# A change to a kernel

A Trainium2 kernel in Tile. Each change is traced through the code before it is run; then its result is given, and at the end why.

## The inputs

From the reference program:

~~~python
D_MODEL = 1024
BATCH = 1
SEQ = 512
DEPTH = 1
D_MIX = D_MODEL
D_ATTN = D_MIX // 2
D_LRU = D_MIX - D_ATTN
HEAD_DIM = 64
N_ATTN_HEADS = D_ATTN // HEAD_DIM
N_LRU_BLOCKS = 8
LRU_BLOCK = D_LRU // N_LRU_BLOCKS
CONV_WIDTH = 4
LRU_C = 8.0
Q_BLOCK = 128
N_GROUPS = 4
EXPERTS_PER_GROUP = 4
N_EXPERTS = N_GROUPS * EXPERTS_PER_GROUP
TOP_K_IN_GROUP = 2
D_EXPERT = D_MODEL // 2
LN_EPS = 1e-5
RMS_EPS = 1e-6
NEG_INF = -1e30
DEEPNORM_ALPHA = (2.0 * DEPTH) ** 0.25
DEEPNORM_BETA = (8.0 * DEPTH) ** -0.25
D_IN = 3 * D_ATTN + N_ATTN_HEADS + 2 * D_LRU
kernel_name = "fox_rglru_hmoe_adaln_deepnorm_block"
_first_inputs = setup_inputs
_narrow_inputs = setup_inputs
~~~

The reference program's inputs, by name, type and shape:

~~~text
x: float32 [1, 512, 1024]
c: float32 [1, 1024]
w_ada: float32 [1, 1024, 6144]
b_ada: float32 [1, 6144]
w_in: float32 [1, 1024, 2568]
b_f: float32 [1, 8]
conv_w: float32 [1, 4, 512]
conv_b: float32 [1, 512]
w_rg: float32 [1, 8, 64, 64]
b_rg: float32 [1, 512]
w_ig: float32 [1, 8, 64, 64]
b_ig: float32 [1, 512]
lru_lambda: float32 [1, 512]
g_attn: float32 [1, 512]
g_lru: float32 [1, 512]
w_out: float32 [1, 1024, 1024]
ln1_g: float32 [1, 1024]
ln1_b: float32 [1, 1024]
w_grp: float32 [1, 1024, 4]
b_grp: float32 [1, 4]
w_exp: float32 [1, 1024, 16]
b_exp: float32 [1, 16]
w_e_gate: float32 [1, 16, 1024, 512]
w_e_up: float32 [1, 16, 1024, 512]
w_e_down: float32 [1, 16, 512, 1024]
ln2_g: float32 [1, 1024]
ln2_b: float32 [1, 1024]
~~~

## The kernel

This version passes the check below. Parts that the changes do not touch are left out, as marked.

~~~python
from contextlib import ExitStack
import concourse.bass as bass
import concourse.tile as tile
from concourse import mybir
from concourse._compat import with_exitstack
from concourse.masks import make_identity
F32 = mybir.dt.float32
F32R = mybir.dt.float32r
BF = mybir.dt.bfloat16
I32 = mybir.dt.int32
AF = mybir.ActivationFunctionType
OP = mybir.AluOpType
AX = mybir.AxisListType
PSUM = bass.MemoryType.PSUM
DRAM = bass.MemoryType.DRAM
ET = mybir.EngineType
S = 512
D = 1024
NT = 4
NH = 8
NE = 16
DE = 512
NST = 2
CAPS = [128] * NST + [192, 160, 128, 112, 96, 96, 80, 80] + [64] * 6
XCAP = 64
SEQ = [0, 1, 10, 2, 4, 11, 3, 5, 12, 6, 7, 13, 8, 9, 14, 15]
NSLOT = 32
LOV = (1672,)
NPRE_ = 3
PG = (1,)
ALPHA = 2.0 ** 0.25
BIG = 8192
MAN = {ET.SP, ET.PE}
def TAIL(d):
    S, N, T, PV, oh, oe, L, SS, RT, RE, RL, UM, UMv, UA, UAv, SX = (d[k] for k in ("S_", "N_", "T_", "PV_", "oh", "oe", "L", "SS", "RT", "RE", "RL", "UM", "UMv", "UA", "UAv", "SX"))
    open_e3, ada11, ada2, ahead, pre_split, st = (d[k] for k in ("open_e3", "ada11", "ada2", "ahead", "pre_split", "st"))
    return [
        S[9], oh(3, 0), T[8], N[9], PV[7], oe(3, 0),
        S[10], oh(3, 1), T[9], N[10], PV[8], oe(3, 1), SS[2],
        oh(2, 0), L[3][0], T[10], PV[9], oe(2, 0), ada11,
        oh(2, 1), L[3][1], PV[10], SS[1], oe(2, 1), open_e3,
        oh(1, 0), L[3][2], L[2][0], SS[0], oe(1, 0), L[3][3], L[2][1], oh(1, 1), RT[3], oe(1, 1),
        RE[3], L[2][2], L[1][0], oh(0, 0), UM[3], RL[3], L[2][3], oe(0, 0), L[1][1], oh(0, 1), RT[2], RE[2],
        oe(0, 1), L[0][0], L[1][2], UA[3], L[0][1], RL[2], SX[3], UMv[2], L[0][2], L[1][3], UA[2], RT[1], RE[1],
        L[0][3], RT[0], RE[0], RL[1], UMv[1], UA[1], UM[0], SX[2], SX[1], ahead(3), ada2(11), UA[0],
        pre_split(0), pre_split(1), RL[0], SX[0],
    ]
@with_exitstack
def block_kernel(ctx, tc, x, c, w_ada, b_ada, w_in, b_f, conv_w, conv_b, w_rg, b_rg, w_ig, b_ig,
                 lru_lambda, g_attn, g_lru, w_out, ln1_g, ln1_b, w_grp, b_grp, w_exp, b_exp,
                 w_e_gate, w_e_up, w_e_down, ln2_g, ln2_b, out, dbg=None):
    nc = tc.nc
    V, A, G, T, SP = nc.vector, nc.scalar, nc.gpsimd, nc.tensor, nc.sync
    dbg = dbg or {}
    cnt = [0]
    def mark(n):
        if "_marks" in dbg:
            dbg["_marks"].append((nc.next_id(), n))
    def nm(p):
        cnt[0] += 1
        return f"{p}{cnt[0]}"
    cp = ctx.enter_context(tc.tile_pool(name="cp", bufs=1))
    tp = ctx.enter_context(tc.tile_pool(name="tp", bufs=10))
    sp_ = ctx.enter_context(tc.tile_pool(name="sp", bufs=4))
    pp = ctx.enter_context(tc.tile_pool(name="pp", bufs=8, space=PSUM))
    dp = ctx.enter_context(tc.tile_pool(name="dp", bufs=1, space=DRAM))
    ctx.enter_context(tc.manual_schedule(engines=MAN))
    def const(shape, dt, name):
        return cp.tile(shape, dt, name=name)
    def t2k(shape, dt=F32, name="t2k"):
        return tp.tile(shape, dt, tag="t2k", name=nm(name))
    def sm(shape, dt=F32, name="sm"):
        return sp_.tile(shape, dt, tag=name, name=nm(name))
    def ps(shape=(128, 512), dt=F32):
        return pp.tile(list(shape), dt, tag="ps", name=nm("ps"))
    def split(hi, lo, src):
        A.copy(hi, src)
        V.tensor_sub(lo, src, hi.bitcast(F32))
    def mm3(o, l, r, start, stop):
        T.matmul(o, l[0], r[0], start=start, stop=False)
        T.matmul(o, l[0], r[1], start=False, stop=False)
        T.matmul(o, l[1], r[0], start=False, stop=stop)
    def bcast_row(dram_row, n):
        return bass.AP(tensor=dram_row.tensor, offset=dram_row.offset, ap=[[0, 128], [1, n]])
    mark('constants')
    ident = const([128, 128], F32, "ident")
    make_identity(nc, ident)
    utri = t2k([128, 128], name="utri")
    G.memset(utri, 1.0)
    G.affine_select(utri, utri, pattern=[[1, 128]], compare_op=OP.is_gt, fill=0.0, base=0, channel_multiplier=-1)
    utrib = const([128, 128], BF, "utrib")
    V.tensor_copy(utrib, utri)
    onesb = const([128, 128], BF, "onesb")
    G.memset(onesb, 1.0)
    ones1 = const([128, 1], F32, "ones1")
    G.memset(ones1, 1.0)
    nhalf = const([128, 4], F32, "nhalf")
    G.memset(nhalf, -0.5)
    selp = const([128, 8], F32, "selp")
    V.tensor_add(selp, ident[:, 0:8], ident[:, 32:40])
    V.tensor_add(selp, selp, ident[:, 64:72])
    V.tensor_add(selp, selp, ident[:, 96:104])
    s4 = const([128, 1], F32, "s4")
    V.tensor_reduce(s4, ident[:, 0:97:32], axis=AX.X, op=OP.add)
    s5 = const([128, 128], F32, "s5")
    V.tensor_add(s5, s4.to_broadcast([128, 128]), ident[:, 1:2].to_broadcast([128, 128]))
    iota1 = t2k([128, 128], name="iota1")
    G.iota(iota1, pattern=[[1, 128]], base=1, channel_multiplier=0, allow_small_or_imprecise_dtypes=True)
    iota1b = const([128, 128], BF, "iota1b")
    V.tensor_copy(iota1b, iota1)
    cidx = const([128, NT, 2], BF, "cidx")
    G.iota(cidx[:, :, 0], pattern=[[0, NT]], base=0, channel_multiplier=1, allow_small_or_imprecise_dtypes=True)
    G.iota(cidx[:, :, 1], pattern=[[128, NT]], base=-BIG, channel_multiplier=0, allow_small_or_imprecise_dtypes=True)
    desc4 = const([128, 4], F32, "desc4")
    G.iota(desc4, pattern=[[-1, 4]], base=4, channel_multiplier=0, allow_small_or_imprecise_dtypes=True)
    desc16 = const([128, 16], F32, "desc16")
    G.iota(desc16, pattern=[[-1, 16]], base=16, channel_multiplier=0, allow_small_or_imprecise_dtypes=True)
    eio = const([128, 16], F32, "eio")
    G.iota(eio, pattern=[[1, 16]], base=0, channel_multiplier=0, allow_small_or_imprecise_dtypes=True)
    half = const([128, 1], F32, "half")
    V.tensor_single_scalar(half, ident[:, 0:1], 0.0, op=OP.mult)
    V.tensor_scalar(half[64:128], half[64:128], 1.0, None, op0=OP.add)
    keyb = const([128, 16], F32, "keyb")
    V.tensor_scalar(keyb, eio, -1.0, None, op0=OP.mult)
    for e in range(NST):
        V.tensor_scalar(keyb[:, e:e + 1], keyb[:, e:e + 1], 1e6 * (NST - e), None, op0=OP.add)
    NC_ = (S - min(CAPS)) // XCAP
    thr = const([128, 16, NC_], F32, "thr")
    p_ = 0
    while p_ < 16:
        n_ = 1
        while p_ + n_ < 16 and CAPS[p_ + n_] == CAPS[p_]:
            n_ += 1
        G.iota(thr[:, p_:p_ + n_, :], pattern=[[0, n_], [XCAP, NC_]], base=CAPS[p_], channel_multiplier=0,
               allow_small_or_imprecise_dtypes=True)
        p_ += n_
    mark('small parameters')
    c8 = t2k([8, 128], name="c8")
    SP.dma_start(c8, c.rearrange("o (k p) -> (o k) p", p=128))
    v64 = t2k([80, 128], name="v64")
    G.memset(v64[0:8], 0.0)
    A.dma_start(v64[8:24], b_ada[0, 0:2048].rearrange("(k p) -> k p", p=128))
    A.dma_start(v64[64:80], b_ada[0, 3072:5120].rearrange("(k p) -> k p", p=128))
    for r0, src in ((40, conv_b), (44, b_rg), (48, b_ig), (52, lru_lambda), (56, g_attn), (60, g_lru)):
        A.dma_start(v64[r0:r0 + 4], src.rearrange("o (k p) -> (o k) p", p=128))
# ... lines 146 to 151 left out
    ph = tc.alloc_tile_pool(name="ph", bufs=1, side="left")
    def m4(shape, dt, name="m4"):
        return ph.tile(shape, dt, tag="m4", bufs=6, name=nm(name))
    mh = [m4([128, 2, S], F32R, "mh") for _ in range(2)]
    ml = [m4([128, 2, S], F32R, "ml") for _ in range(2)]
    psel = tc.alloc_tile_pool(name="psel", bufs=1, side="left")
    identr = psel.tile([128, 128], F32R, name="identr")
# ... lines 159 to 162 left out
    mnegr = psel.tile([128, 128], F32R, name="mnegr")
    V.tensor_copy(mnegr, mneg)
    p0 = tc.alloc_tile_pool(name="p0", bufs=1, side="left")
    xt0 = [p0.tile([128, D], F32, name=f"x0{t}") for t in range(NT)]
    for t in range(NT):
        SP.dma_start(xt0[t], x[0, t * 128:(t + 1) * 128, :])
    rw = tc.alloc_tile_pool(name="rw", bufs=1, side="right")
    r1 = tc.alloc_tile_pool(name="r1", bufs=1, side="right")
    uh = r1.tile([128, 8, S], F32R, name="uh")
    ul = r1.tile([128, 8, S], F32R, name="ul")
    pz = tc.alloc_tile_pool(name="pz", bufs=1, side="right")
    NRW, NHL = 5, 4
    RAW = (rw, "raw", NRW)
    ring = [RAW] * NRW
    def raw(shape, name="raw", src=None):
        if src is None:
            src = ring[0]
            ring.append(ring.pop(0))
        pool, tag, n = src
        return pool.tile(shape, F32, tag=tag, bufs=n, name=nm(name))
    def hilo(shape):
        return (rw.tile(shape, F32R, tag="whi", bufs=NHL, name=nm("whi")),
                rw.tile(shape, F32R, tag="wlo", bufs=NHL, name=nm("wlo")))
# ... lines 186 to 198 left out
    hi_.__exit__(None, None, None)
    def ada_load(j, src=None):
        ws = []
        for kh in range(4):
            w = raw([128, 2, 512], "wa", src)
            SP.dma_start(w, w_ada[0, kh * 256:(kh + 1) * 256, j * 512:(j + 1) * 512].rearrange("(k p) n -> p k n", p=128))
            ws.append(w)
        return ws
    def ada_part(ws):
        mark("ada_part"+"-".join(str(z) for z in ()))
        p = ps()
        for k in range(8):
            kk = k % 4
            T.matmul(p[32 * kk:32 * kk + 32, :], cb[:, k, :], ws[k // 2][:, k % 2, :], start=k < 4, stop=k >= 4)
        part = t2k([128, 512], F32, "part")
        A.copy(part, p)
        return part
# ... lines 216 to 220 left out
    def ada_T(j, part):
        p = ps()
        for b in range(4):
            T.matmul(p[:, b:b + 1], part[:, b * 128:(b + 1) * 128], s4, start=True, stop=True)
        o, b0, dst, shift = (j % 2) * 4, *{0: (8, shT, True), 1: (16, sc1T, False), 3: (64, shfT, True), 4: (72, scfT, False)}[j // 2]
        if shift:
            V.tensor_add(dst[:, o:o + 4], p[:, 0:4], vt[:, b0 + o:b0 + o + 4])
        else:
            V.scalar_tensor_tensor(dst[:, o:o + 4], p[:, 0:4], 1.0, vt[:, b0 + o:b0 + o + 4], op0=OP.add, op1=OP.add)
    def rsqrt(dst, src, n=1):
        G.tensor_tensor(dst, src, nhalf[:, 0:n], op=OP.pow)
    def ln_stats(src):
        st = sm([128, 2, 6], name="st")
        for h in range(2):
            V.bn_stats(st[:, h, :], src[:, h * 512:(h + 1) * 512])
        mv = sm([128, 2], name="mv")
        V.bn_aggr(mv, st)
        ve = sm([128, 1], name="ve")
        V.tensor_scalar(ve, mv[:, 1:2], 1e-5, None, op0=OP.add)
        rs = sm([128, 1], name="rs")
        rsqrt(rs, ve)
        return mv[:, 0:1], rs
    mark('u = LN(x) * (1 + sc) +')
    xnT = p0.tile([128, 8, S], F32, name="xnT")
    def lnx(t):
        mark("lnx"+"-".join(str(z) for z in (t,)))
        mu, rs = ln_stats(xt0[t])
        V.tensor_scalar(xt0[t], xt0[t], mu, rs, op0=OP.subtract, op1=OP.mult)
        for g in range(2):
            p = ps([128, 4, 128])
            for b in range(4):
                T.transpose(p[:, b, :], xt0[t][:, (g * 4 + b) * 128:(g * 4 + b + 1) * 128], ident)
            (A.copy if g else V.tensor_copy)(xnT[:, g * 4:g * 4 + 4, t * 128:(t + 1) * 128], p)
    def win_load(c0):
        mark("win_load"+"-".join(str(z) for z in ()))
        r = raw([128, 8, 128], "wi")
        SP.dma_start(r, w_in[0, :, c0:c0 + 128].rearrange("(k p) n -> p k n", p=128))
        hl = hilo([128, 8, 128])
        A.copy(hl[0], r)
        (V if c0 in LOV else G if 1536 <= c0 else V).tensor_sub(hl[1], r, hl[0].bitcast(F32))
        return hl
# ... lines 262 to 266 left out
    def w_ahead():
        if len(whl) < len(wseq):
            whl.append(win_load(wseq[len(whl)]))
    pn = [0]
    def next_w():
        hl = whl[pn[0]]
        pn[0] += 1
        return hl
    u = (uh, ul)
    NPRE = NPRE_
    def u_half(g):
        for k in range(g * 4, g * 4 + 4):
            V.tensor_scalar(xnT[:, k, :], xnT[:, k, :], sc1T[:, k:k + 1], shT[:, k:k + 1], op0=OP.mult, op1=OP.add)
            A.copy(uh[:, k, :], xnT[:, k, :])
            (G if k in (5, 7) else V).tensor_sub(ul[:, k, :], xnT[:, k, :], uh[:, k, :].bitcast(F32))
    pre = []
    wf = p0.tile([128, 8, 32], F32, name="wf")
    A.dma_start(wf, w_in[0, :, 1536:1568].rearrange("(k p) n -> p k n", p=128))
    pfq = ps()
    def f_half(g):
        for k in range(4):
            T.matmul(pfq[32 * k:32 * k + 32, :], wf[:, g * 4 + k, :], xnT[:, g * 4 + k, :], start=g == 0, stop=g == 1)
    def proj_half(n, g):
        if g == 0:
            pre.append(ps())
        for k in range(g * 4, g * 4 + 4):
            mm3(pre[n], [w[:, k, :] for w in whl[n]], [w[:, k, :] for w in u], k == 0, k == 7)
    ws2 = ada_load(2, (pz, "pz", 4))
    ws0 = ada_load(0, RAW)
    w_ahead()
    ws3 = ada_load(3, (pz, "pz", 4))
    w_ahead()
    ws1 = ada_load(1, RAW)
    w_ahead()
    bdr = []
    for wsrc in (w_rg, w_ig):
# ... lines 303 to 307 left out
        bdr.append(r)
    part = ada_part(ws2)
    lnx(0)
    pst = ps()
# ... lines 312 to 316 left out
    lnx(3)
    part = ada_part(ws0)
    ada_T(0, part)
    u_half(0)
    f_half(0)
    proj_half(0, 0)
    ada_T(3, ada_part(ws3))
    ada_T(1, ada_part(ws1))
    u_half(1)
    for n in range(1, NPRE):
# ... lines 327 to 364 left out
    def proj():
        mark("proj"+"-".join(str(z) for z in ()))
        n = pn[0]
        hl = next_w()
        w_ahead()
        if n < NPRE:
            proj_half(n, 1)
            return pre[n]
        p = ps()
        for k in range(8):
            mm3(p, [w[:, k, :] for w in hl], [w[:, k, :] for w in u], k == 0, k == 7)
        return p
    rows = {}
    def ada_row1(j, src=None):
        part = ada_part(ada_load(j, src))
        G.dma_start(part[1:2, :], b_ada[0:1, j * 512:(j + 1) * 512])
        return part
    def ada_row2(j, part):
        mark("ada_row2"+"-".join(str(z) for z in (j,)))
        p = ps()
        T.matmul(p, s5, part, start=True, stop=True)
        o = slice((j % 2) * 512, (j % 2) * 512 + 512)
        if j < 6:
            V.tensor_scalar(gtm[:, o], p, 1.0, None, op0=OP.add)
        else:
            A.activation(gtf[:, o], p, AF.Identity, bias=1.0)
    gtm = psel.tile([128, D], F32, name="gtm")
    gtf = const([128, D], F32, "gtf")
    mark('fgate')
    sel = psel.tile([128, NH, 128], F32R, name="sel")
    V.tensor_copy(sel, selp.unsqueeze(2).to_broadcast([128, NH, 128]))
    ncum = psel.tile([128, S], F32R, name="ncum")
# ... lines 397 to 402 left out
    pl = tc.alloc_tile_pool(name="pl", bufs=1, side="left", reuse_waits="tile")
    bd = []
    def split_bd():
        for g, r in enumerate(bdr):
            hl = (pl.tile([128, 4, 128], F32R, name=f"bdh{g}"), pl.tile([128, 4, 128], F32R, name=f"bdl{g}"))
            split(hl[0], hl[1], r)
            bd.append(hl)
    la = pl.tile([128, 4, S], F32, name="la")
    lb = pl.tile([128, 4, S], F32, name="lb")
    lx = pl.tile([128, 4, S], F32, name="lx")
    def lru_conv(i, p):
        mark("lru_conv"+"-".join(str(z) for z in (i,)))
        xb = pl.tile([128, 3 + S], F32, tag="xb", bufs=2, name=nm("xb"))
# ... lines 416 to 432 left out
        A.activation(tr, pr, AF.Tanh, bias=hbr[:, i:i + 1], scale=0.5)
        ti = t2k([128, S], name="ti")
        A.activation(ti, pi, AF.Tanh, bias=hbr[:, 4 + i:5 + i], scale=0.5)
# ... lines 436 to 447 left out
        A.activation(fa, fa, AF.Ln, bias=1.0)
# ... lines 449 to 467 left out
    f_chain()
    parts = {}
    for i in range(2, 4):
        pg.append(proj())
        parts[2 + i] = ada_row1(2 + i)
    for i in range(4):
        A.activation(lb[:, i, :], lb[:, i, :], AF.Sqrt, scale=0.25)
# ... lines 475 to 485 left out
    def lru_ss():
        mark("lru_ss"+"-".join(str(z) for z in ()))
        for i in range(1, 4):
            G.tensor_add(lb[:, 0, :], lb[:, 0, :], lb[:, i, :])
        ssL = ps([128, 4])
        for t in range(NT):
            T.matmul(ssL[:, t:t + 1], lb[:, 0, t * 128:(t + 1) * 128], ones1, start=True, stop=True)
        V.tensor_scalar(rL, ssL, 1.0 / 512, 1e-6, op0=OP.mult, op1=OP.add)
        for t in range(NT):
            rsqrt(rL[:, t:t + 1], rL[:, t:t + 1])
# ... lines 496 to 498 left out
    def v_trans(g, vt_):
        mark("v_trans"+"-".join(str(z) for z in (g,)))
        p = ps([128, NT, 128])
        for t in range(NT):
            T.transpose(p[:, t, :], vt_[:, t * 128:(t + 1) * 128], ident)
        o = slice(g * 128, g * 128 + 128)
        split(vv[0][:, :, o], vv[1][:, :, o], p)
    for g in range(4):
        p = proj()
        if g == 1:
            lru_ss()
            pl.release()
            pa = tc.alloc_tile_pool(name="pa", bufs=1, side="left", reuse_waits="tile")
            vv = [pa.tile([128, NT, 512], F32R, name=f"v{j}") for j in range(2)]
# ... lines 513 to 517 left out
        if g < 2:
            ada_row2(4 + g, parts[4 + g])
        parts[6 + g] = ada_part(ada_load(6 + g))
        if g >= 2:
            ada_T(4 + g, parts[4 + g])
    qk = {}
    def qk_evac(i, n, p):
        mark("qk_evac"+"-".join(str(z) for z in (i,)))
        hl = [pa.tile([128, S], F32R, name=nm("qk")) for j in range(2)]
        if n == 0:
            A.mul(hl[0], p, 0.125)
            V.scalar_tensor_tensor(hl[1], p, 0.125, hl[0].bitcast(F32), op0=OP.mult, op1=OP.subtract)
        else:
            A.copy(hl[0], p)
            V.tensor_sub(hl[1], p, hl[0].bitcast(F32))
        qk[i, n] = hl
    qk_evac(0, 0, proj())
    v_trans(3, vT[3])
    ada_T(8, parts[8])
    qk_evac(0, 1, proj())
    ada_T(9, parts[9])
    scsh = dp.tile([2, D], F32, name="scsh")
    pst = ps()
    T.transpose(pst[0:16, 0:128], sfT, ident)
    sfr = t2k([16, 128], name="sfr")
    A.copy(sfr, pst[0:16, 0:128])
    G.dma_start(scsh.rearrange("a (k p) -> (a k) p", p=128), sfr)
    SP.dma_start(wr[:, :, 0:4], w_grp[0].rearrange("(k p) n -> p k n", p=128))
    SP.dma_start(wr[:, :, 4:20], w_exp[0].rearrange("(k p) n -> p k n", p=128))
    SP.dma_start(brow[:, 0:4], bcast_row(b_grp, 4))
    SP.dma_start(brow[:, 4:20], bcast_row(b_exp, 16))
    def fold_router():
        p = ps([128, 20])
        for k in range(8):
            T.matmul(p, shfT[:, k:k + 1].to_broadcast([128, 128]), wr[:, k, :], start=k == 0, stop=k == 7)
        V.tensor_add(brow, brow, p)
        V.tensor_mul(wr, wr, scfT.unsqueeze(2).to_broadcast([128, 8, 20]))
    st = {}
    def proj_chunks(i, n):
        def go(c):
            def f_():
                mark("proj_chunks"+"-".join(str(z) for z in (i,n,)))
                if c == 0:
                    st["hl"] = next_w()
                    w_ahead()
                    st["p"] = ps()
                hl, p = st["hl"], st["p"]
                for k in (2 * c, 2 * c + 1):
                    mm3(p, [w[:, k, :] for w in hl], [w[:, k, :] for w in u], k == 0, k == 7)
                if c == 3:
                    qk_evac(i, n, p)
            return f_
        return [go(c) for c in range(4)]
    def wo_raw(k):
        mark("wo_raw"+"-".join(str(z) for z in ()))
        r = raw([128, D], "wo", RAW)
        SP.dma_start(r, w_out[0, k * 128:(k + 1) * 128, :])
        (V if k % 2 else G).tensor_mul(r, r, gtm)
        return r
    def wo_fold(r, gcol):
        mark("wo_fold"+"-".join(str(z) for z in ()))
        hl = hilo([128, D])
        g = vt[:, gcol:gcol + 1]
        A.mul(hl[0], r, g)
        V.scalar_tensor_tensor(hl[1], r, g, hl[0].bitcast(F32), op0=OP.mult, op1=OP.subtract)
        return hl
    def load_wo(n, k0):
        def f_():
            st[n] = [wo_raw(k0 + k) for k in range(4)]
        return f_
    def fold_wo(n, gcol, ks):
        def f_():
            for k in ks:
                st[n][k] = wo_fold(st[n][k], gcol + k)
        return f_
    def open_e1():
        r1.release()
        st["e1"] = tc.alloc_tile_pool(name="e1", bufs=1, side="right", reuse_waits="tile")
        st["er"] = (st["e1"], "er", NE1)
        st["xt"] = [raw([128, D], "xt", st["er"]) for t in range(NT)]
        for t in range(NT):
            SP.dma_start(st["xt"][t], x[0, t * 128:(t + 1) * 128, :])
    def x_alpha(t):
        def f_():
            A.mul(X(t), X(t), ALPHA)
        return f_
    def X(t):
        return st["xt"][t]
    def lru_out(t, h):
        def f_():
            mark("lru_out"+"-".join(str(z) for z in (t,h,)))
            p = ps()
            for k in range(4):
                mm3(p, [m[k // 2][:, k % 2, t * 128:(t + 1) * 128] for m in (mh, ml)],
                    [w[:, h * 512:(h + 1) * 512] for w in st["woL"][k]], k == 0, k == 3)
            xs = X(t)[:, h * 512:(h + 1) * 512]
            return lambda: V.scalar_tensor_tensor(xs, p, rL[:, t:t + 1], xs, op0=OP.mult, op1=OP.add)
        return f_
    def ada1(j):
        def f_():
            parts[j] = ada_row1(j, st["er"])
        return f_
    def ada2(j):
        return lambda: ada_row2(j, parts[j])
    def load_rows():
        for n_, src in (("g1", ln1_g), ("b1", ln1_b), ("scf", scsh[1:2, :]), ("shf", scsh[0:1, :])):
            rowt[n_] = raw([128, D], n_, st["er"])
            SP.dma_start(rowt[n_], bcast_row(src, D))
    rowt = {}
    mark('expert weights')
    NE1, NE3, NE2 = 8, 8, 4
    wq = {}
    def e_src(e):
        for w in (w_e_gate, w_e_up):
            for g in range(4):
                if isinstance(e, int):
                    yield [128, 2, DE], w[0, e, g * 256:(g + 1) * 256, :].rearrange("(k p) n -> p k n", p=128)
                else:
                    yield [128, 2, DE], w[0, bass.ds(e, 1), g * 256:(g + 1) * 256, :].rearrange("o (k p) n -> p (o k) n", p=128)
        for g in range(4):
            if isinstance(e, int):
                yield [128, D], w_e_down[0, e, g * 128:(g + 1) * 128, :]
            else:
                yield [128, D], w_e_down[0, bass.ds(e, 1), g * 128:(g + 1) * 128, :].rearrange("o p n -> p (o n)")
    def e_split(r, eng=None):
        hl = hilo(list(r.shape))
        A.copy(hl[0], r)
        (eng or V).tensor_sub(hl[1], r, hl[0].bitcast(F32))
        return hl
    def e_load(e, n0=0, n1=12):
        mark("e_load"+"-".join(str(z) for z in ()))
        ws = []
        for shape, src in list(e_src(e))[n0:n1]:
            r = raw(shape, "er")
            SP.dma_start(r, src)
            ws.append(r)
        return ws
    mark('attention')
    u2d = dp.tile([S, D], F32, name="u2d")
    x2d = dp.tile([S, D], F32, name="x2d")
    lg = const([128, NT, 20], F32, "lg")
    rA = const([128, 4], F32, "rA")
    sqs, ats, prs, pts = {}, {}, {}, {}
    def n_pairs(qi):
        return (4, 2, 1, 1)[qi]
    def att_S(qi, i):
        mark("att_S"+"-".join(str(z) for z in (qi,i,)))
        ke, npr = (qi + 1) * 128, n_pairs(qi)
        qs = slice(qi * 128, ke)
        nmx = sm([128, 2, 4], name="nmx")
        ss = sm([128, 2, 4], name="ss")
        pr = [t2k([128, npr, ke], name="pr") for _ in range(2)]
        lg_ = [ps([128, npr, ke]) for _ in range(2)]
        for n in range(npr):
            for j in range(2):
                b = 64 * j
                o = lg_[j][:, n, :]
                ql = [q[b:b + 64, qs] for q in qk[i + n, 0]]
                kl = [k[b:b + 64, 0:ke] for k in qk[i + n, 1]]
                T.matmul(o, sel[b:b + 64, 2 * (i + n) + j, :], ncum[b:b + 64, 0:ke], start=True, stop=False)
                T.matmul(o, ql[0], kl[0], start=False, stop=False)
                T.matmul(o, ql[0], kl[1], start=False, stop=False)
                T.matmul(o, ql[1], kl[0], start=False, stop=False)
                T.matmul(lg_[j][:, n, qs], identr, mnegr, start=False, stop=True)
        for j in range(2):
            V.tensor_reduce(nmx[:, j, 0:npr], lg_[j], axis=AX.X, op=OP.max, negate=True)
        for n in range(npr):
            for j in range(2):
                A.activation(pr[j][:, n, :], lg_[j][:, n, :], AF.Exp, bias=nmx[:, j, n:n + 1], accum_out=ss[:, j, n:n + 1])
        prs[qi, i] = pr, ss
    def att_N(qi, i):
        mark("att_N"+"-".join(str(z) for z in (qi,i,)))
        pr, ss = prs[qi, i]
        rc = sm([128, 2, 4], name="rcs")
        npr = n_pairs(qi)
        V.reciprocal(rc[:, :, 0:npr], ss[:, :, 0:npr])
        for n in range(npr):
            for j in range(2):
                V.tensor_scalar(pr[j][:, n, :], pr[j][:, n, :], rc[:, j, n:n + 1], None, op0=OP.mult)
    def att_T(qi, i):
        mark("att_T"+"-".join(str(z) for z in (qi,i,)))
        pr = prs.pop((qi, i))[0]
        pts[qi, i] = []
        cols = [[(pr[j][:, q, :], kb) for j in range(2)] for q in range(n_pairs(qi)) for kb in range(qi + 1)]
        for k0 in range(0, len(cols), 2):
            cs = cols[k0:k0 + 2]
            p = ps([128, 2, 2, 128])
            for n, c in enumerate(cs):
                for j, (src, kb) in enumerate(c):
                    T.transpose(p[:, n, j, :], src[:, kb * 128:(kb + 1) * 128], ident)
            hl = [t2k([128, 2, 2, 128], F32R, "pt") for _ in range(2)]
            split(hl[0][:, 0:len(cs)], hl[1][:, 0:len(cs)], p[:, 0:len(cs)])
            pts[qi, i].append(hl)
    def att_PV(qi, i):
        mark("att_PV"+"-".join(str(z) for z in (qi,i,)))
        if i == 0:
            ats[qi] = m4([128, 2, 4, 128], F32R, "at")
            sqs[qi] = t2k([128, 4, 128], name="sq")
        npr = n_pairs(qi)
# ... lines 717 to 735 left out
    def att_ss(qi):
        mark("att_ss"+"-".join(str(z) for z in (qi,)))
        asq = ps([128, 1])
        for k in range(4):
            T.matmul(asq, sqs[qi][:, k, :], ones1, start=k == 0, stop=k == 3)
        V.tensor_scalar(rA[:, qi:qi + 1], asq, 1.0 / 512, 1e-6, op0=OP.mult, op1=OP.add)
        rsqrt(rA[:, qi:qi + 1], rA[:, qi:qi + 1])
# ... lines 743 to 750 left out
        A.activation(jk, src, AF.Square, bias=nmu, accum_out=vs)
# ... lines 752 to 756 left out
    def out_half(qi, h):
        def f_():
            mark("out_half"+"-".join(str(z) for z in (qi,h,)))
            p = ps()
            for k in range(4):
                mm3(p, (ats[qi][:, 0, k, :], ats[qi][:, 1, k, :]), [w[:, h * 512:(h + 1) * 512] for w in st["woA"][k]], k == 0, k == 3)
            xs = X(qi)[:, h * 512:(h + 1) * 512]
            osum[qi, h] = sm([128, 1], name=f"xsum{h}")
            return lambda: V.scalar_tensor_tensor(xs, p, rA[:, qi:qi + 1], xs, op0=OP.mult, op1=OP.add, accum_out=osum[qi, h])
        return f_
    def ln_sum(sums):
        nmu = sm([128, 1], name="nmu1")
        V.tensor_scalar(nmu, sums[0], sums[1], -1.0 / D, op0=OP.add, op1=OP.mult)
        return nmu
    def ln_sq(src, nmu):
        jk = t2k([128, D], BF, "jk")
        vs = sm([128, 1], name="vs1")
        A.activation(jk, src, AF.Square, bias=nmu, accum_out=vs)
        return vs
    def ln_rs(vs):
        rs = sm([128, 1], name="rs1")
        G.tensor_scalar(vs, vs, 1.0 / D, 1e-5, op0=OP.mult, op1=OP.add)
        rsqrt(rs, vs)
        return rs
    def out_ln(qi):
        mark("out_ln"+"-".join(str(z) for z in (qi,)))
        hs = [slice(h * 512, h * 512 + 512) for h in range(2)]
        d = {}
        def s1():
            nmu = ln_sum([osum[qi, 0], osum[qi, 1]])
            d["vs"] = ln_sq(X(qi), nmu)
            d["tmp"] = [t2k([128, 512], name="xg1") for _ in hs]
            for h, o in enumerate(hs):
                V.scalar_tensor_tensor(d["tmp"][h], X(qi)[:, o], nmu, rowt["g1"][:, o], op0=OP.add, op1=OP.mult)
            d["rs"] = ln_rs(d["vs"])
        def s2():
            d["s"] = [sm([128, 1], name=f"x1sum{h}") for h in range(2)]
            for h, o in enumerate(hs):
                V.scalar_tensor_tensor(X(qi)[:, o], d["tmp"][h], d["rs"], rowt["b1"][:, o], op0=OP.mult, op1=OP.add, accum_out=d["s"][h])
            if "x1" in dbg:
                G.dma_start(dbg["x1"][qi * 128:(qi + 1) * 128, :], X(qi))
        def s3():
            nmu = ln_sum(d["s"])
            d["vs"] = ln_sq(X(qi), nmu)
            d["rs"], d["nmu"] = ln_rs(d["vs"]), nmu
        def s4():
            u2s[qi] = m4([128, D], F32, "u2")
            for o in hs:
                V.tensor_scalar(u2s[qi][:, o], X(qi)[:, o], d["nmu"], d["rs"], op0=OP.add, op1=OP.mult)
        return [s1, s2, s3, s4]
    u2Ts = {}
    def route_T(qi):
        mark("route_T"+"-".join(str(z) for z in (qi,)))
        u2Ts[qi] = [ps([128, 4, 128]) for _ in range(2)]
        for b in range(8):
            T.transpose(u2Ts[qi][b // 4][:, b % 4, :], u2s[qi][:, b * 128:(b + 1) * 128], ident)
    def route_E(qi):
        for g in range(2):
            t = t2k([128, 4, 128], name="u2T")
            (V.tensor_copy if g and not qi else A.copy)(t, u2Ts[qi][g])
            u2Ts[qi][g] = t
    u2o = {}
    def u2_mul(qi, eng=None, dst=None):
        u2o[qi] = u2s[qi] if dst is None else dst
        (eng or G).tensor_mul(u2o[qi], u2s[qi], rowt["scf"])
    def u2_add(qi, eng=None):
        (eng or G).tensor_add(u2o[qi], u2o[qi], rowt["shf"])
        G.dma_start(u2d[qi * 128:(qi + 1) * 128, :], u2o[qi])
    def store_x(qi):
        A.mul(X(qi), X(qi), ALPHA)
        A.dma_start(x2d[qi * 128:(qi + 1) * 128, :], X(qi))
    ecol = const([16, 1], F32, "ecol")
    keybT = const([16, 1], F32, "keybT")
    def order_consts():
        G.iota(ecol, pattern=[[0, 1]], base=0, channel_multiplier=1, allow_small_or_imprecise_dtypes=True)
        G.tensor_scalar(keybT, ecol, -1.0, float(NST), op0=OP.mult, op1=OP.add)
        G.tensor_scalar(keybT, keybT, 0.0, 1e6, op0=OP.max, op1=OP.mult)
        G.tensor_sub(keybT, keybT, ecol)
    def route_L(qi):
        mark("route_L"+"-".join(str(z) for z in (qi,)))
        def f_():
            pl = ps([128, 20])
            for k in range(8):
                T.matmul(pl, u2Ts[qi][k // 4][:, k % 4, :], wr[:, k, :], start=k == 0, stop=k == 7)
            V.tensor_add(lg[:, qi, :], pl, brow)
        return f_
    queue = [(SEQ[0], k) for k in range(8)]
    for n, p in enumerate(SEQ):
        queue += [(q, k) for q in SEQ[n + 1:n + 2] for k in range(8)] + [(p, k) for k in range(8, 12)]
    eid = {p: p for p in range(NST)}
    def load_next(n=1):
        for _ in range(n):
            p, k = queue.pop(0)
            if p not in eid:
                eid[p] = SP.value_load(st["ordi"][0:1, p:p + 1], min_val=0, max_val=NE - 1)
            wq.setdefault(p, []).extend(e_load(eid[p], k, k + 1))
    def ahead(n):
        return lambda: load_next(n)
    def none():
        pass
    def ada11_load():
        st["w11"] = ada_load(11, RAW)
    def ada11():
        parts[11] = ada_part(st["w11"])
        A.dma_start(parts[11][1:2, :], b_ada[0:1, 11 * 512:12 * 512])
    L = {t: out_ln(t) for t in range(NT)}
    SS = [lambda t=t: att_ss(t) for t in range(NT)]
    fills = {
        3: [(proj_chunks(1, 0) + proj_chunks(1, 1), [], []),
            (proj_chunks(2, 0) + proj_chunks(2, 1) + [w_ahead, load_wo("woL", 4)], [], []),
            ([fold_wo("woL", 60, (0, 1))] + proj_chunks(3, 0) + [fold_wo("woL", 60, (2,))] + proj_chunks(3, 1),
             [open_e1, fold_wo("woL", 60, (3,))], []),
            ([], [x_alpha(0), lru_out(0, 0)], [])],
        2: [([lru_out(0, 1), load_wo("woA", 0), x_alpha(1)], [lru_out(1, 0)], []),
            ([x_alpha(2), x_alpha(3), lru_out(1, 1)], [lru_out(2, 0), ada1(10)], []),
            ([lru_out(2, 1), SS[3]], [lru_out(3, 0), load_rows], []),
            ([lru_out(3, 1)], [ada2(10), fold_router, fold_wo("woA", 56, range(4)), ada11_load], [])],
    }
    units = [(qi, i) for qi in (3, 2, 1, 0) for i in range(0, 4, n_pairs(qi))]
    ms = tc.manual_schedule(engines=MAN | {ET.Activation, ET.DVE, ET.Pool})
    ms.__enter__()
    order_consts()
    att_S(*units[0])
    att_N(*units[0])
    for n, (qi, i) in enumerate(units[:8]):
        post = []
        for f_ in fills[qi][i][0]:
            post.append(f_())
        att_S(*units[n + 1])
        for f_ in post:
            if f_:
                f_()
        post = []
        for f_ in fills[qi][i][1]:
            post.append(f_())
        for f_ in fills[qi][i][2]:
            f_()
        att_T(qi, i)
        att_N(*units[n + 1])
        if n:
            att_PV(*units[n - 1])
        for f_ in post:
            if f_:
                f_()
    mark('tail')
    S_, N_, T_, PV_ = ([lambda f=f, u=u: f(*u) for u in units] for f in (att_S, att_N, att_T, att_PV))
    OH = {(t, h): out_half(t, h) for t in range(NT) for h in range(2)}
    ev = {}
    def oh(t, h):
        def f_():
            ev[t, h] = OH[t, h]()
        return f_
    def oe(t, h):
        return lambda: ev.pop((t, h))()
    RT = [lambda t=t: route_T(t) for t in range(NT)]
    RE = [lambda t=t: route_E(t) for t in range(NT)]
    RL = [route_L(t) for t in range(NT)]
    UM = [lambda t=t: u2_mul(t, V if t < 1 else G, None if t else m4([128, D], F32, "u2o")) for t in range(NT)]
    UMv = [lambda t=t: u2_mul(t, V) for t in range(NT)]
    UA, UAv = ([lambda t=t, e=e: u2_add(t, e) for t in range(NT)] for e in (G, V))
    SX = [lambda t=t: store_x(t) for t in range(NT)]
    def open_e3():
        pa.release()
        psel.release()
        st["er3"] = tc.alloc_tile_pool(name="er3", bufs=1, side="left", reuse_waits="tile")
        st["e2p"] = tc.alloc_tile_pool(name="e2", bufs=1, side="left", reuse_waits="tile")
        st["xg"] = [st["e2p"].tile([128, D], F32, name=f"xg{j}") for j in range(3)]
        for t_ in st["xg"]:
            G.memset(t_, 0.0)
        ring[:] = [RAW] * NRW + [(st["er3"], "er3", NE3)] * NE3 + [(st["e2p"], "er2", NE2)] * NE2 + [st["er"]] * NE1
        load_next(17)
    hl0 = []
    def pre_split(g):
        return lambda: hl0.append(e_split(wq[0][g]))
    for f_ in TAIL(locals()):
        f_()
    er3, e2p, xg = st["er3"], st["e2p"], st["xg"]
    mark('routing')
    prt = tc.alloc_tile_pool(name="prt", bufs=1, side="right", reuse_waits="tile")
    def rt(shape, name, dt=F32):
        return prt.tile(shape, dt, name=nm(name))
    def bc(ap, shape, ax):
        return ap.unsqueeze(ax).to_broadcast(shape)
    gl = lg[:, :, 0:4]
    el = lg[:, :, 4:20]
    s44, s416 = [128, NT, 4], [128, NT, 16]
    gm = rt([128, NT], "gm")
    V.tensor_reduce(gm, gl, axis=AX.X, op=OP.max)
    def first_max(val, mx, shape, desc, name, op=OP.is_equal):
        eq = prt.tile(shape, F32, tag="fq", bufs=1, name=nm("fq"))
        V.tensor_tensor(eq, val, bc(mx, shape, 2), op=OP.is_ge)
        V.tensor_mul(eq, eq, bc(desc, shape, 1))
        fm_ = rt([128, NT], name + "m")
        V.tensor_reduce(fm_, eq, axis=AX.X, op=OP.max)
        oh = rt(shape, name + "o")
        V.tensor_tensor(oh, eq, bc(fm_, shape, 2), op=op)
        return oh
    other = first_max(gl, gm, s44, desc4, "g", OP.not_equal)
    em = rt(s416, "em")
    s444 = [128, NT, 4, 4]
    V.scalar_tensor_tensor(em.rearrange("p t (g j) -> p t g j", g=4), bc(other, s444, 3), -1e30,
                           el.rearrange("p t (g j) -> p t g j", g=4), op0=OP.mult, op1=OP.add)
    m1 = rt([128, NT], "m1")
    V.tensor_reduce(m1, em, axis=AX.X, op=OP.max)
    oh1 = first_max(em, m1, s416, desc16, "e1")
    em2 = rt(s416, "em2")
    V.scalar_tensor_tensor(em2, oh1, -3e30, em, op0=OP.mult, op1=OP.add)
    m2 = rt([128, NT], "m2")
    V.tensor_reduce(m2, em2, axis=AX.X, op=OP.max)
    oh2 = first_max(em2, m2, s416, desc16, "e2")
    mkb = rt(s416, "mkb", BF)
    V.tensor_add(mkb, oh1, oh2)
    ppos = ps([128, NT, 16])
    for t in range(NT):
        T.matmul(ppos[:, t, :], utrib, mkb[:, t, :], start=True, stop=t == 0)
        for t0 in range(t):
            T.matmul(ppos[:, t, :], onesb, mkb[:, t0, :], start=False, stop=t0 == t - 1)
    pcnt = ps([128, 16])
    for t in range(NT):
        T.matmul(pcnt, onesb, mkb[:, t, :], start=t == 0, stop=t == NT - 1)
    posb = rt(s416, "posb", BF)
    V.scalar_tensor_tensor(posb, ppos, 1.0, mkb, op0=OP.add, op1=OP.mult)
    def weights():
        gd = rt(s44, "gd")
        V.tensor_tensor(gd, gl, bc(gm, s44, 2), op=OP.subtract)
        gx = rt(s44, "gx")
        A.activation(gx, gd, AF.Exp)
        gw = rt([128, NT], "gw")
        V.tensor_reduce(gw, gx, axis=AX.X, op=OP.add)
        dd = rt([128, NT], "dd")
        V.tensor_sub(dd, m2, m1)
        A.activation(dd, dd, AF.Exp)
        den = rt([128, NT], "den")
        V.tensor_scalar(den, dd, 1.0, None, op0=OP.add)
        V.tensor_mul(den, den, gw)
        wk = [rt([128, NT], f"wk{k}") for k in range(2)]
        V.reciprocal(wk[0], den)
        V.tensor_mul(wk[1], wk[0], dd)
        wm = rt(s416, "wm")
        V.tensor_mul(wm, oh1, bc(wk[0], s416, 2))
        w2_ = rt(s416, "w2_")
        V.tensor_mul(w2_, oh2, bc(wk[1], s416, 2))
        V.tensor_add(wm, wm, w2_)
        return wm
    def weight_parts(w):
        wb = rt([128, NT, 16, 3], "wb", BF)
        r_ = rt(s416, "wr_")
        V.tensor_copy(wb[:, :, :, 0], w)
        V.tensor_sub(r_, w, wb[:, :, :, 0])
        V.tensor_copy(wb[:, :, :, 1], r_)
        V.tensor_sub(r_, r_, wb[:, :, :, 1])
        V.tensor_copy(wb[:, :, :, 2], r_)
        return wb
    pc = ps([16, 1])
    for t in range(NT):
        T.matmul(pc, mkb[:, t, :], onesb[:, 0:1], start=t == 0, stop=t == NT - 1)
    cntT = rt([16, 1], "cntT")
    pm = rt([16, 16], "pm")
    pos = rt(s416, "pos")
    def order():
        mark("order"+"-".join(str(z) for z in ()))
        V.tensor_copy(cntT, pc)
        keyT = rt([16, 1], "keyT")
        V.scalar_tensor_tensor(keyT, cntT, 16.0, keybT, op0=OP.mult, op1=OP.add)
        key = rt([16, 16], "key")
        V.scalar_tensor_tensor(key, pcnt[0:16, :], 16.0, keyb[0:16, :], op0=OP.mult, op1=OP.add)
        V.scalar_tensor_tensor(pos, ppos, 1.0, mkb, op0=OP.add, op1=OP.mult)
        rank = rt([16, 1], "rank")
        V.scalar_tensor_tensor(key, key, keyT, ones1[0:16, :].to_broadcast([16, 16]), op0=OP.is_gt, op1=OP.mult, accum_out=rank)
        V.tensor_scalar(pm, eio[0:16, :], rank, None, op0=OP.is_equal)
    def spread(col):
        p = ps([128, 16])
        T.matmul(p, col.to_broadcast([16, 128]), pm, start=True, stop=True)
        return p
    def by_expert(src):
        pT = ps([16, NT, 128])
        for t in range(NT):
            T.transpose(pT[:, t, :], src[:, t, :], ident)
        sT = t2k([16, NT, 128], name="sT")
        A.copy(sT, pT)
        return sT
    def by_position(sT):
        p = ps(s416)
        for t in range(NT):
            T.matmul(p[:, t, :], sT[:, t, :], pm, start=True, stop=True)
        return p
# ... lines 1043 to 1046 left out
    def ix_tile():
        return sp_.tile([128, 2], I32, tag="ixp", bufs=10, name=nm("ix"))
    def next_xg():
        gcount[0] += 1
        return xg[gcount[0] % 3]
    def idx_mm(oh):
        pi = ps([128, 1])
        for t in range(NT):
            for j in range(2):
                T.matmul(pi, oh[t], cidx[:, t, j:j + 1], start=t + j == 0, stop=t + j == NT)
        return pi
    def tok(dst, pi):
        V.tensor_scalar(dst, pi, float(BIG), None, op0=OP.add)
    def w_slots(oh, wt):
        pw = ps([128, 3])
        for t in range(NT):
            T.matmul(pw, oh[t], wt(t), start=t == 0, stop=t == NT - 1)
        w = sp_.tile([128, 1], F32, tag="wsl", bufs=10, name=nm("wsl"))
        V.tensor_reduce(w, pw, axis=AX.X, op=OP.add)
        return w
    def gather(g, ix, n):
        G.indirect_dma_start(out=g[0:n, :], out_offset=None, in_=u2d,
                             in_offset=bass.IndirectOffsetOnAxis(ap=ix[0:n, 0:1], axis=0),
                             bounds_check=S - 1, oob_is_err=False)
    def small_ix(pi):
        ix = ix_tile()
        c1 = sm([128, 1], name="c1")
        tok(c1, pi)
        V.tensor_copy(ix[:, 0:1], c1)
        V.scalar_tensor_tensor(ix[:, 1:2], c1, 2.0, half, op0=OP.mult, op1=OP.add)
        return ix
    def e_index(p):
        mark("e_index"+"-".join(str(z) for z in (p,)))
        res = []
        if CAPS[p] == 64:
            oh = t2k([128, NT, 2, 64], BF, "oh")
            V.tensor_tensor(oh, iota1b[:, 0:64].unsqueeze(1).unsqueeze(1).to_broadcast([128, NT, 2, 64]),
                            posb[:, :, p].unsqueeze(2).unsqueeze(2).to_broadcast([128, NT, 2, 64]), op=OP.is_equal)
            ohs = [oh[:, t, :, :].rearrange("p a b -> p (a b)") for t in range(NT)]
            ix = small_ix(idx_mm(ohs))
            g = next_xg()
            gather(g, ix, 64)
            return [(ix, g, ohs)]
        for c_ in range((CAPS[p] + 127) // 128):
            src = posb[:, :, p]
            if c_:
                src = sm([128, NT], BF, "posc")
                V.tensor_scalar(src, posf[0][:, :, p], -128.0 * c_, None, op0=OP.add)
            oh = t2k([128, NT, 128], BF, "oh")
            V.tensor_tensor(oh, bc(iota1b, [128, NT, 128], 1), bc(src, [128, NT, 128], 2), op=OP.is_equal)
            ohs = [oh[:, t, :] for t in range(NT)]
            ix = ix_tile()
            tok(ix[:, 0:1], idx_mm(ohs))
# ... lines 1100 to 1103 left out
    def e_w(p, gs, wb):
        return [w_slots(g[2], lambda t: wb[:, t, p, :]) for g in gs]
    def e_xt(p, gs):
        mark("e_xt"+"-".join(str(z) for z in (p,)))
# ... lines 1108 to 1126 left out
    def small_half(ws, xT, w0):
        p = ps([128, 256])
        for k in range(8):
            for h in range(2):
                T.matmul(p[64 * h:64 * h + 64, :], xT[:, k, :], ws[w0 + k // 2][:, k % 2, h * 256:(h + 1) * 256],
                         start=k == 0, stop=k == 7)
        return p
    def small_ht(hh):
        pt = ps([128, 2, 128])
        for j in range(2):
            T.transpose(pt[:, j, :], hh[:, j * 128:(j + 1) * 128], ident)
        hT = t2k([128, 2, 128], name="xhT")
        A.copy(hT, pt)
        return hT
    def small_down(ws, hT, ix, w):
        py = ps()
        for k in range(4):
            for h in range(2):
                T.matmul(py[64 * h:64 * h + 64, :], hT[:, k % 2, (k // 2) * 64:(k // 2) * 64 + 64],
                         ws[8 + k][:, h * 512:(h + 1) * 512], start=k == 0, stop=k == 3)
        y = m4([128, 512], F32, "yx")
        for h in range(2):
            r = slice(64 * h, 64 * h + 64)
            V.scalar_tensor_tensor(y[r, :], py[r, :], w[r, :], gtf[r, h * 512:(h + 1) * 512], op0=OP.mult, op1=OP.mult)
        G.indirect_dma_start(out=x2h, out_offset=bass.IndirectOffsetOnAxis(ap=ix[:, 1:2], axis=0), in_=y, in_offset=None,
                             bounds_check=2 * S - 1, oob_is_err=False, compute_op=OP.add)
    def e_half(p, xT, w0):
        mark("e_half"+"-".join(str(z) for z in (p,)))
        if CAPS[p] == 64:
            return [small_half(wq[p], xT[0], w0)]
        acc = [ps() for _ in xT]
        for g in range(4):
            hl = hl0[g] if (p, w0) == (0, 0) and g < len(hl0) else e_split(wq[p][w0 + g], G if g in PG else None)
            for o, xc_ in zip(acc, xT):
                for kk in range(2):
                    k = g * 2 + kk
                    mm3(o, [a[:, k, :] for a in xc_], [a[:, kk, :] for a in hl], k == 0, k == 7)
        return acc
    def e_act(pgs, pus):
        mark("e_act"+"-".join(str(z) for z in ()))
        res = []
        for pg, pu in zip(pgs, pus):
            n = pg.shape[1]
            sg = t2k([128, n], name="sg")
            A.activation(sg, pg, AF.Silu)
            V.tensor_mul(sg, sg, pu)
            res.append(sg)
        return res
# ... lines 1175 to 1216 left out
    pord = spread(ecol)
    st["ordi"] = ordi = rt([128, 16], "ordi", I32)
    V.tensor_copy(ordi, pord)
    pposP = by_position(posT)
# ... lines 1221 to 1229 left out
    for n, p in enumerate(SEQ):
        nxt = SEQ[n + 1] if n + 1 < NE else None
        lst = SEQ[n - 1]
        while len(wq.get(p, ())) < 12:
            load_next()
        pg = e_half(p, xT, 0)
        if n == 0:
# ... lines 1237 to 1253 left out
        if n == 1:
# ... lines 1255 to 1259 left out
            NF = 16 * NC_
# ... lines 1261 to 1272 left out
    for src in (ln2_g, ln2_b):
        pool, tag, n = ring.pop(0)
        rowt2.append(pool.tile([128, D], F32, tag=tag, bufs=n, name=nm("row2")))
        SP.dma_start(rowt2[-1], bcast_row(src, D))
    g2, b2 = rowt2
    nlp = nc.values_load(nxs[0:1, 0:1], min_val=0, max_val=NSLOT)
    with tc.For_i(0, nlp, 1) as it:
# ... lines 1280 to 1302 left out
        for j in range(3):
            V.tensor_copy(xw[:, :, j], xr)
            if j < 2:
                V.tensor_sub(xr, xr, xw[:, :, j])
        oh = t2k([128, NT, 2, 64], BF, "xoh")
        V.tensor_tensor(oh, iota1b[:, 0:64].unsqueeze(1).unsqueeze(1).to_broadcast([128, NT, 2, 64]),
                        xp.unsqueeze(2).unsqueeze(2).to_broadcast([128, NT, 2, 64]), op=OP.is_equal)
        ohs = [oh[:, t, :, :].rearrange("p a b -> p (a b)") for t in range(NT)]
        ix = small_ix(idx_mm(ohs))
        w = w_slots(ohs, lambda t: xw[:, t, :])
        gather(xgx, ix, 64)
        xTx = e_xt(NE - 1, [(ix, xgx, ohs)])[0]
# ... lines 1315 to 1322 left out
    def fin1(t):
        mark("fin1"+"-".join(str(z) for z in (t,)))
        nmu = sm([128, 1], name="nmu2")
        jk = t2k([128, D], BF, "jk")
        A.activation(jk, ys[t], AF.Identity, scale=-1.0 / D, accum_out=nmu)
        vs = ln_sq(ys[t], nmu)
        for o in hs:
            V.scalar_tensor_tensor(ys[t][:, o], ys[t][:, o], nmu, g2[:, o], op0=OP.add, op1=OP.mult)
        return ln_rs(vs)
    def fin2(t, rs):
        mark("fin2"+"-".join(str(z) for z in (t,)))
        y = ys[t]
        for o in hs:
            V.scalar_tensor_tensor(y[:, o], y[:, o], rs, b2[:, o], op0=OP.mult, op1=OP.add)
            SP.dma_start(out[0, t * 128:(t + 1) * 128, o], y[:, o])
# ... lines 1338 to 1342 left out
    fin2(NT - 1, fs[NT - 1])
    e2p.release()
    er3.release()
    ph.release()
    prt.release()
    st["e1"].release()
    rw.release()
_INS = ["x", "c", "w_ada", "b_ada", "w_in", "b_f", "conv_w", "conv_b", "w_rg", "b_rg", "w_ig", "b_ig", "lru_lambda",
        "g_attn", "g_lru", "w_out", "ln1_g", "ln1_b", "w_grp", "b_grp", "w_exp", "b_exp", "w_e_gate", "w_e_up",
        "w_e_down", "ln2_g", "ln2_b"]
_OUTS = [((1, S, D), "float32")]
def kernel(**inputs):
# ... lines 1355 to 1359 left out
    for name in _INS:
        a = _np.ascontiguousarray(inputs[name])
        arrays[f"in_{name}_dram"] = a
        args.append(nc.dram_tensor(f"in_{name}_dram", a.shape, mybir.dt.from_np(a.dtype), kind="ExternalInput").ap())
    for i, (shape, dtype) in enumerate(_OUTS):
        dt = mybir.dt.from_np(_np.dtype(dtype))
        args.append(nc.dram_tensor(f"out_{i}_dram", shape, dt, kind="ExternalOutput").ap())
# ... lines 1367 to 1371 left out
~~~

## The check

Each version is built for the chip and then run in the instruction-level simulator with its race detector on. The run must end, and the outputs must be finite and agree with the reference within bounds. A version can fail by a data race, a semaphore race, a deadlock, NaN or inf, wrong values, a read of memory that it has not written, or a refusal by the build. The simulator fills memory that was never written with NaN and refuses most reads of bytes that still belong to an earlier tile. Tile gives a tile its slot at its first write; tiles of one tag take their slots in the order in which the code first writes them, while other ready work may be reordered; a deadlock over slots is found when the kernel is built.

## Change 1, to the kernel above

~~~diff
--- before.py
+++ after.py
@@ -33,17 +33,17 @@
 MAN = {ET.SP, ET.PE}
 def TAIL(d):
     S, N, T, PV, oh, oe, L, SS, RT, RE, RL, UM, UMv, UA, UAv, SX = (d[k] for k in ("S_", "N_", "T_", "PV_", "oh", "oe", "L", "SS", "RT", "RE", "RL", "UM", "UMv", "UA", "UAv", "SX"))
-    open_e3, ada11, ada2, ahead, pre_split, st = (d[k] for k in ("open_e3", "ada11", "ada2", "ahead", "pre_split", "st"))
+    open_e3, ada1, ada2, ahead, pre_split = (d[k] for k in ("open_e3", "ada1", "ada2", "ahead", "pre_split"))
     return [
         S[9], oh(3, 0), T[8], N[9], PV[7], oe(3, 0),
         S[10], oh(3, 1), T[9], N[10], PV[8], oe(3, 1), SS[2],
-        oh(2, 0), L[3][0], T[10], PV[9], oe(2, 0), ada11,
+        oh(2, 0), L[3][0], T[10], PV[9], oe(2, 0),
         oh(2, 1), L[3][1], PV[10], SS[1], oe(2, 1), open_e3,
         oh(1, 0), L[3][2], L[2][0], SS[0], oe(1, 0), L[3][3], L[2][1], oh(1, 1), RT[3], oe(1, 1),
         RE[3], L[2][2], L[1][0], oh(0, 0), UM[3], RL[3], L[2][3], oe(0, 0), L[1][1], oh(0, 1), RT[2], RE[2],
-        oe(0, 1), L[0][0], L[1][2], UA[3], L[0][1], RL[2], SX[3], UMv[2], L[0][2], L[1][3], UA[2], RT[1], RE[1],
-        L[0][3], RT[0], RE[0], RL[1], UMv[1], UA[1], UM[0], SX[2], SX[1], ahead(3), ada2(11), UA[0],
-        pre_split(0), pre_split(1), RL[0], SX[0],
+        ada1(10), ada1(11), ahead(5), oe(0, 1), L[0][0], L[1][2], UA[3], L[0][1], RL[2], SX[3], UMv[2], L[0][2], L[1][3], UA[2], RT[1], RE[1],
+        L[0][3], ada2(10), RT[0], RE[0], RL[1], UMv[1], UA[1], UM[0], SX[2], SX[1], ahead(3), RL[0], UA[0],
+        pre_split(0), pre_split(1), ada2(11), SX[0],
     ]
 @with_exitstack
 def block_kernel(ctx, tc, x, c, w_ada, b_ada, w_in, b_f, conv_w, conv_b, w_rg, b_rg, w_ig, b_ig,
@@ -613,12 +613,6 @@
             xs = X(t)[:, h * 512:(h + 1) * 512]
             return lambda: V.scalar_tensor_tensor(xs, p, rL[:, t:t + 1], xs, op0=OP.mult, op1=OP.add)
         return f_
-    def ada1(j):
-        def f_():
-            parts[j] = ada_row1(j, st["er"])
-        return f_
-    def ada2(j):
-        return lambda: ada_row2(j, parts[j])
     def load_rows():
         for n_, src in (("g1", ln1_g), ("b1", ln1_b), ("scf", scsh[1:2, :]), ("shf", scsh[0:1, :])):
             rowt[n_] = raw([128, D], n_, st["er"])
@@ -854,11 +848,17 @@
         return lambda: load_next(n)
     def none():
         pass
+    def ada10_load():
+        st["w10"] = ada_load(10, st["er"])
     def ada11_load():
         st["w11"] = ada_load(11, RAW)
-    def ada11():
-        parts[11] = ada_part(st["w11"])
-        A.dma_start(parts[11][1:2, :], b_ada[0:1, 11 * 512:12 * 512])
+    def ada1(j):
+        def f_():
+            parts[j] = ada_part(st[f"w{j}"])
+            A.dma_start(parts[j][1:2, :], b_ada[0:1, j * 512:(j + 1) * 512])
+        return f_
+    def ada2(j):
+        return lambda: ada_row2(j, parts[j])
     L = {t: out_ln(t) for t in range(NT)}
     SS = [lambda t=t: att_ss(t) for t in range(NT)]
     fills = {
@@ -868,9 +868,9 @@
              [open_e1, fold_wo("woL", 60, (3,))], []),
             ([], [x_alpha(0), lru_out(0, 0)], [])],
         2: [([lru_out(0, 1), load_wo("woA", 0), x_alpha(1)], [lru_out(1, 0)], []),
-            ([x_alpha(2), x_alpha(3), lru_out(1, 1)], [lru_out(2, 0), ada1(10)], []),
+            ([x_alpha(2), x_alpha(3), lru_out(1, 1)], [lru_out(2, 0), ada10_load], []),
             ([lru_out(2, 1), SS[3]], [lru_out(3, 0), load_rows], []),
-            ([lru_out(3, 1)], [ada2(10), fold_router, fold_wo("woA", 56, range(4)), ada11_load], [])],
+            ([lru_out(3, 1)], [fold_router, fold_wo("woA", 56, range(4)), ada11_load], [])],
     }
     units = [(qi, i) for qi in (3, 2, 1, 0) for i in range(0, 4, n_pairs(qi))]
     ms = tc.manual_schedule(engines=MAN | {ET.Activation, ET.DVE, ET.Pool})
@@ -923,8 +923,8 @@
         st["xg"] = [st["e2p"].tile([128, D], F32, name=f"xg{j}") for j in range(3)]
         for t_ in st["xg"]:
             G.memset(t_, 0.0)
-        ring[:] = [RAW] * NRW + [(st["er3"], "er3", NE3)] * NE3 + [(st["e2p"], "er2", NE2)] * NE2 + [st["er"]] * NE1
-        load_next(17)
+        ring[:] = [(st["er3"], "er3", NE3)] * NE3 + [(st["e2p"], "er2", NE2)] * NE2 + [RAW] * NRW + [st["er"]] * NE1
+        load_next(12)
     hl0 = []
     def pre_split(g):
         return lambda: hl0.append(e_split(wq[0][g]))
~~~

### Trace

1. The diff, hunk by hunk.
 - `TAIL` names: `ada11` and `st` dropped, `ada1` added.
 - `TAIL` order: `ada11` removed after `oe(2, 0)`; `ada1(10), ada1(11), ahead(5)` inserted before `oe(0, 1)`; `ada2(10)` after `L[0][3]`; `RL[0]` moved earlier and `ada2(11)` later. These touch PSUM tag `ps`, `part` tiles of tag `t2k`, and `gtf`.
 - Old `ada1`/`ada2` removed beside `lru_out`.
 - New `ada10_load` takes four tiles from `st["er"]`; new `ada1(j)` runs `ada_part(st[f"w{j}"])` and adds the bias row by an Activation-queue DMA.
 - `fills[2][1]`: `ada1(10)` becomes `ada10_load`. `fills[2][3]`: `ada2(10)` goes.
 - `open_e3`: the ring is reordered to er3, er2, RAW, er, and `load_next(17)` becomes `load_next(12)`.

2. Names. `TAIL(locals())` needs `ada1`, `ada2`, `open_e3`, `ahead` and `pre_split`; all are local functions of `block_kernel` by then. `ada1` and `ada2` are now defined ahead of `fills`, and no printed line between the old and new definitions calls them. `st["w10"]` is set in `fills[2][1]` and `st["w11"]` in `fills[2][3]`, both before `TAIL`. The names resolve.

3. The expert loads and the ring. Formerly `load_next(17)` plus `ahead(3)` gave 20 loads; now 12 + 5 + 3 = 20. New placement: loads 1 to 8 in `er3` (8 buffers), 9 to 12 in `er2` (4 buffers), 13 to 17 in `raw` (5 buffers), 18 to 20 in `er`. The RAW slots hold `w11` (four tiles) until `ada_part` of `ada1(11)`. `ahead(5)` comes right after `ada1(11)` in `TAIL`, so its fifth raw load does not sit ahead of the reader that frees its slot. `queue` yields (0, 0..7), (1, 0..7), (0, 8..11): the first 12 loads are experts 0 and 1, both already in `eid` since `NST` is 2. Even all 20 loads need only experts 0 and 1, so `st["ordi"]` is not read too early. The ring holds up.

4. The `er` tag in time order. `NE1` is 8, so `st["er"]` has eight slots.
 - `open_e1` (fills[3][2]) makes `xt` for t = 0..3: `st["xt"] = [raw([128, D], "xt", st["er"]) for t in range(NT)]`. Four slots, first written by SP DMAs.
 - `ada10_load` (fills[2][1]) runs `ada_load(10, st["er"])`: `for kh in range(4)`, `w = raw([128, 2, 512], "wa", src)` and an SP DMA. Four more slots; 8 of 8 are taken.
 - `load_rows` (fills[2][2]) makes `g1`, `b1`, `scf`, `shf` with `raw([128, D], n_, st["er"])`, each written by `SP.dma_start(rowt[n_], ...)`. These are tiles 9 to 12 of a tag of 8.
 Question: what frees a slot for `g1`?

5. In the passing kernel `ada1(10)` did load and `ada_part` together in fills[2][1]. Its matmuls read `ws[k // 2][:, k % 2, :]` on PE in that unit, so the four `wa` tiles were done before `load_rows` and the rows took their places. After the change the only readers of `st["w10"]` are the matmuls of `ada_part(st["w10"])` in `TAIL`'s `ada1(10)`, which stands after `RT[2], RE[2]`.

6. Could an `xt` slot come free instead? `X(t)` is read and written by `lru_out`, `out_half`, `out_ln` and finally `store_x`. The first `store_x` is `SX[3]`, later in `TAIL` than `ada1(10)`, and it follows `L[3][1]`, which itself reads `rowt["b1"]`. So no `xt` slot is freed without the rows. The slot of `g1` can only come from a `w10` tile.

7. What stands in front of `ada1(10)` on PE? PE is in `MAN`, so its order is the order of the code. Before `ada1(10)` come `RT[3]` and `RT[2]`. `route_T(3)` runs `T.transpose(u2Ts[qi][b // 4][:, b % 4, :], u2s[qi][:, ...], ident)`. It needs `u2s[3]`, written by `L[3][3]` (`s4`) from `X(3)`, `d["nmu"]` and `d["rs"]`. Those follow `L[3][1]` (`s2`), which reads `d["tmp"]` and `rowt["b1"]`. `d["tmp"]` is written by `L[3][0]` (`s1`): `V.scalar_tensor_tensor(d["tmp"][h], X(qi)[:, o], nmu, rowt["g1"][:, o], ...)`.

8. The circle with its links:
 - PE matmuls of `ada_part(st["w10"])` stand behind the transposes of `RT[3]` in PE order.
 - `RT[3]` waits for `u2s[3]`, hence for DVE's `L[3][0]`.
 - `L[3][0]` waits for the SP DMA into `rowt["g1"]`.
 - That DMA waits for a slot of tag `er`, which is released by the matmuls of `ada_part(st["w10"])`.
 Each link is a data dependency, a slot release or an order in a manually scheduled engine. DVE is also manual in this region (`ms` adds `ET.DVE`), so nothing can be pulled forward around it.

9. Could the scheduler escape by moving `ada_part` earlier? `MAN = {ET.SP, ET.PE}` covers PE for the whole kernel and `ms` covers the others here. SP is manual as well, so the blocked DMA of `g1` also holds `ada11_load` and the expert loads behind it. Nothing printed between `ada10_load` and `load_rows` uses the `w10` tiles; the intervening fills are `lru_out(2, 1)`, `SS[3]` and `lru_out(3, 0)`. The partly omitted `att_PV` is given no `w10` tile by any printed line. The circle stays closed.

10. Remaining places. `ada_row2(10)` writes `gtf[:, 0:512]` and `ada_row2(11)` the other half; `gtf` is read in `small_down`, after `TAIL`. The bias row goes by `A.dma_start` to `part[1:2, :]`, SBUF, fp32 to fp32, legal on that queue, and the matmul with `s5` depends on it. `RL[0]` still follows `RE[0]` and reads converted `u2Ts`. `pre_split(0)` reads `wq[0][0]`, whose shape [128, 2, 512] is independent of the pool. `hi_.__exit__`-style scopes are untouched. PSUM: `ada_part` takes one bank of eight and frees it by `A.copy(part, p)`; no second fault appears here. Pool sizes do not change.

11. Weighing. The one fault found is the over-subscription of tag `er`: 4 `xt` + 4 `w10` + 4 rows over 8 slots, with the release of `w10` placed behind consumers of the rows. It does not depend on timing and comes while the build assigns slots, before any value is computed. The forecast is a deadlock over slots, found at the build.

Verdict before the run: it deadlocks (chance of passing: 3 in 100).

### Result

The version deadlocked.

~~~text
DeadlockException: Deadlock detected!
Tile g1404_2099 (needed by I-2100, InstDMACopy from kernel.py::619) is waiting for a slot of tag 'er' of pool 'e1' (bufs=8); all of that tag's slots are held by wa381_1998, wa382_2000, wa383_2002, wa384_2004, xt324_1720, xt325_1721, xt326_1722, xt327_1723.
If the tiles on a line above must be live at the same time, raise bufs= for their tag or give some of them another tag.
  line 1367, in kernel: with tile.TileContext(nc) as tc:
~~~

## Trying a fix

Steps 4 to 8 found this fault. In the message, xt324 to xt327 are the tiles of `open_e1`, wa381 to wa384 are those of `ada10_load`, and g1404 is the first tile of `load_rows`: the ninth claim on `er` with bufs=8. The repair tried here is to hold `w10` outside `er`; `er2` has exactly four buffers, idle until expert load 9.

~~~diff
--- before.py
+++ after.py
@@ -850,5 +850,5 @@
         pass
     def ada10_load():
-        st["w10"] = ada_load(10, st["er"])
+        st["w10"] = ada_load(10, (st["e2p"], "er2", NE2))
     def ada11_load():
         st["w11"] = ada_load(11, RAW)
@@ -869,5 +869,5 @@
             ([], [x_alpha(0), lru_out(0, 0)], [])],
         2: [([lru_out(0, 1), load_wo("woA", 0), x_alpha(1)], [lru_out(1, 0)], []),
-            ([x_alpha(2), x_alpha(3), lru_out(1, 1)], [lru_out(2, 0), ada10_load], []),
+            ([x_alpha(2), x_alpha(3), lru_out(1, 1)], [lru_out(2, 0)], []),
             ([lru_out(2, 1), SS[3]], [lru_out(3, 0), load_rows], []),
             ([lru_out(3, 1)], [fold_router, fold_wo("woA", 56, range(4)), ada11_load], [])],
@@ -925,4 +925,5 @@
             G.memset(t_, 0.0)
         ring[:] = [(st["er3"], "er3", NE3)] * NE3 + [(st["e2p"], "er2", NE2)] * NE2 + [RAW] * NRW + [st["er"]] * NE1
+        ada10_load()
         load_next(12)
     hl0 = []
~~~

Tag `er` now holds four `xt` tiles and four rows, exactly eight. On SP, `w10` and expert loads 1 to 8 need no late reader; load 9 waits for the matmuls of `ada1(10)`, whose predecessors need rows but no expert weight. Loads 18 to 20 still follow three `store_x` calls. Pool sizes stay. The main risk is a second fault hidden so far, in tag `t2k` or PSUM around the moved `ada1` calls, or in left-out lines. Chance of passing: 85 in 100.

The patched version passed the check.

The run confirms that with `w10` in `er2` the build finds slots for every tile and the outputs agree; the patched version was not run on a chip. The patch cures the fault. Holding `w10` outside `er` is one repair and not the only one: consuming the `w10` tiles before `load_rows`, as the kernel did before the change, also frees their slots, but takes back the later `ada_part`. The patch gives up the early load of `w10`, which now starts in `open_e3`, and expert loads 9 to 12, with all later SP loads behind them, wait for the matmuls of `ada1(10)`. No other printed place needs mending.

## Why change 1 failed

A tile waits while all its tag's slots are held, a rule that the message states; the manual order, which comes from the code, puts the release behind the waiter. Before the change `ada_part(ada_load(j, src))` consumed the four `wa` tiles ahead of `load_rows`, so the rows could take their slots.

On a chip. The build stops while the instructions are being ordered, so no program exists and nothing reaches a chip.

The trace in hindsight. The decisive steps were 4 to 8, and they hold. The load counts recount correctly: 12 + 5 + 3 = 20 against 17 + 3 = 20, all for experts 0 and 1. The message confirms step 6, that the `xt` tiles still hold their slots, and step 11, that the build meets the fault. Step 10 found no second fault in the moved matmuls and bias DMA. The failing version stopped in the build and could not show this, but the patched version keeps those lines and passed. Step 9 touched the left-out `att_PV` but relied only on printed arguments.

To carry over. When a change separates a tile's load from its last reader, count the tag's slots over the widened interval, and check whether that reader waits for a tile requested in between, for instance through data, through a slot release or through work that a fixed engine order puts ahead of it.
